# A change to a kernel

A Trainium2 kernel in raw Bass. Each change is traced through the code before it is run; then its result is given, and at the end why.

## The inputs

From the reference program:

~~~python
D_MODEL = 1024
BATCH = 1
SEQ = 256
DEPTH = 2
POOL_WINDOWS = (2, 4, 8, 16)
N_POOL_GROUPS = len(POOL_WINDOWS)
POOL_WIDTH = D_MODEL // 2
POOL_GROUP = POOL_WIDTH // N_POOL_GROUPS
RET_HEADS = 4
RET_QK_DIM = 64
RET_V_DIM = 128
RET_WIDTH = RET_HEADS * RET_V_DIM
RET_CHUNK = 128
ROPE_BASE = 10000.0
AB_SPLITS = (POOL_WIDTH,
             POOL_WIDTH + RET_HEADS * RET_QK_DIM,
             POOL_WIDTH + 2 * RET_HEADS * RET_QK_DIM,
             POOL_WIDTH + 2 * RET_HEADS * RET_QK_DIM + RET_WIDTH)
AB_IN = POOL_WIDTH + 2 * RET_HEADS * RET_QK_DIM + 2 * RET_WIDTH
AB_OUT_IN = POOL_WIDTH + RET_WIDTH
HGRN_HEADS = 8
HGRN_EXPAND = 128
HGRN_FDIM = HGRN_HEADS * HGRN_EXPAND
HGRN_V_DIM = D_MODEL // HGRN_HEADS
HGRN_CHUNK = 32
C_SPLITS = (HGRN_FDIM, 2 * HGRN_FDIM, 2 * HGRN_FDIM + D_MODEL)
C_IN = 2 * HGRN_FDIM + 2 * D_MODEL
PEER_HEADS = 8
PEER_NKEYS = 128
PEER_EXPERTS = PEER_NKEYS * PEER_NKEYS
PEER_KEY_DIM = 256
PEER_HALF = PEER_KEY_DIM // 2
def setup_inputs(seed=0):
    out = dict(first_inputs(seed))
    for name, value in second_inputs(seed + 1).items():
        if name != "x":
            out[name + "_2"] = value
    return out
def setup_inputs(seed=0):
    import zlib
    import numpy as np
    out = dict(_drawn_inputs(seed))
    spreads = {}
    factors = {'pool_scale': 3.306, 'ret_norm_g': 3.698, 'hgrn_norm_g': 4.118}
    for name, (base, spread) in spreads.items():
        noise = np.random.default_rng([zlib.crc32(name.encode()), seed]).standard_normal(out[name].shape)
        drawn = base * np.exp(spread * noise) if base else spread * noise
        out[name] = jnp.asarray(drawn.astype(out[name].dtype))
    for name, factor in factors.items():
        out[name] = (out[name] * factor).astype(out[name].dtype)
    return out
~~~

## The kernel

This version passes the check below. Parts that the changes do not touch are left out, as marked.

~~~python
from contextlib import ExitStack
import numpy as np
import concourse.bass as bass
from concourse import mybir
F32 = mybir.dt.float32
F32R = mybir.dt.float32r
BF16 = mybir.dt.bfloat16
FP16 = mybir.dt.float16
U32 = mybir.dt.uint32
ALU = mybir.AluOpType
ACT = mybir.ActivationFunctionType
AX = mybir.AxisListType.X
P = 128
D = 1024
DC = D // P
T = 256
NT = T // P
META = 16
TM = T + META
SLOTS = 3
# ... lines 21 to 23 left out
KEYS = 128
# ... lines 25 to 33 left out
GB = 16
HALF = GB // 2
PER = GB // 4
BATCHES = T // GB
# ... lines 38 to 45 stand in the diff
RH = 4
CH = 8
CCH = 32
SG, SR, SP_ = 4, 6, 64
SH = SG * SR
SW = SH * SP_
DN_ALPHA = 4.0 ** 0.25
LN_EPS = 1e-5
RMS_EPS = 1e-6
STREAM = [("ab_in", 8, "col"), ("ab_wide", 8, "wide"), ("ab_out", 8, "row"),
# ... lines 56 to 58 left out
          ("s_in", 21, "col"), ("s_gate", 12, "wide"), ("s_conv", 12, "col"), ("s_out", 16, "row"),
          ("wq2", HP, "col"), ("u2", KEYS, "col"), ("v2", KEYS, "row")]
PARTS_OF = {"ab": ("in", "wide", "out"), "c": ("in", "wide", "gate", "out"), "s": ("in", "gate", "conv", "out")}
# ... lines 62 to 69 stand in the diff
    def __add__(self, n):
        return Slab(self.base + n, self.turn)
    def __sub__(self, n):
        return Slab(self.base - n, self.turn)
    @property
    def slot(self):
        return self.base % SLOTS
    def index(self, less=0):
        n = self.base - less
        return n if self.turn is None else self.turn * SLOTS + n
    def round(self, times=1, more=0):
        n = (self.base // SLOTS) * times + more
        return n if self.turn is None else self.turn * times + n
class Batch:
    def __init__(self, base, turn=None):
        self.base, self.turn = base, turn
    def index(self):
        return self.base if self.turn is None else self.turn * TURN + self.base
    def slab(self, first, n):
        at = first + self.base * PER + n
        return Slab(at) if self.turn is None else Slab(at, self.turn * (TURN * PER // SLOTS))
class Steps:
    def __init__(self, eng, sem):
        self.eng, self.sem, self.n = eng, sem, 0
    def do(self, ins):
        ins.then_inc(self.sem, 1)
        self.n += 1
    def join(self, n=None):
        self.eng.wait_ge(self.sem, self.n if n is None else n)
class Kernel:
    def __init__(self, nc, ctx, dram, out, stages):
        self.nc, self.d, self.out = nc, dram, out
        self.stages = stages
        self.first, self.kind, self.cols_before, self.rows_before = {}, [], [0], [0]
        self.count = {}
# ... lines 105 to 119 left out
        def sem(name):
            self.sem_names.append(name)
            return ctx.enter_context(nc.semaphore(name))
# ... lines 123 to 125 left out
        self.x_hi = sb("x_hi", [P, DC, TM], F32R)
        self.x_lo = sb("x_lo", [P, DC, TM], F32R)
        self.h = sb("h_tok", [P, NT, D])
        self.big = sb("work", [P, KEYS * T])
        self.c_hi = [sb(f"c_hi{i}", [P, T], F32R) for i in range(SLOTS)]
        self.c_lo = [sb(f"c_lo{i}", [P, T], F32R) for i in range(SLOTS)]
# ... lines 132 to 139 left out
        self.gate = self.gate_all[:, 0:PARTS * T * 2].rearrange("p (b n t two) -> p b n t two", b=BATCHES, n=PARTS, t=GB)
        self.rest = self.mask2[:, :, :].rearrange("p t i -> p (t i)")[:, 0:2 * T].bitcast(F32)
        self.neg_i1 = sb("neg_i1", [P, T])
# ... lines 143 to 148 stand in the diff
        self.load = [sem(f"slab_loaded{i}") for i in range(SLOTS)]
        self.hi = [sem(f"hi_ready{i}") for i in range(SLOTS)]
        self.lo = [sem(f"lo_ready{i}") for i in range(SLOTS)]
        self.used = sem("slab_used")
# ... lines 153 to 157 left out
        self.h_back = sem("h_loaded_back")
        self.param = [sem(f"norm_param{i}_loaded") for i in range(3)]
        self.dve_step = sem("dve_step")
        self.act_step = sem("act_step")
        self.h_part = sem("h_part_ready")
# ... lines 163 to 169 stand in the diff
        self.xhi = sem("x_hi_ready")
        self.x_ready = sem("x_ready")
        self.rms_in = sem("rms_input_ready")
        self.meta_ready = sem("meta_normed")
        self.var = sem("variance_ready")
        self.sq = sem("squares_ready")
        self.std = sem("std_ready")
        self.stored = sem("output_stored")
        self.keys = sem("keys_loaded")
        self.meta = sem("meta_loaded")
# ... lines 180 to 211 left out
    def rows(self, s, more=0):
        n = self.rows_before[s.base] + more
        return n if s.turn is None else s.turn * SLOTS + n
    def parts_before(self, stage):
        return 4 * self.stages.index(stage)
# ... lines 217 to 227 left out
class Waits:
    def __init__(self, eng):
        self.eng, self.seen = eng, {}
    def next(self, sem, n=1):
        self.skip(sem, n)
        self.eng.wait_ge(sem, self.seen[sem.name])
    def skip(self, sem, n):
        self.seen[sem.name] = self.seen.get(sem.name, 0) + n
    def count(self, sem):
        return self.seen.get(sem.name, 0)
G_AT = (0, 2 * D, 4 * D)
NORMED = 6 * D
# ... lines 240 to 248 left out
def view(t, at, *shape, p=P):
    n = int(np.prod(shape))
    v = t[0:p, at:at + n]
    if len(shape) == 1:
        return v
    names = "abcd"[:len(shape)]
    sizes = dict(zip(names[1:], shape[1:], strict=True))
    return v.rearrange(f"p ({' '.join(names)}) -> p {' '.join(names)}", **sizes)
class Lay:
    def __init__(self, k, at, end=KEYS * T):
        self.k, self.at, self.end = k, at, end
# ... lines 260 to 264 left out
def slab_view(k, s):
    return (k.w_hi[s.slot][:, :].rearrange("p (c n) -> p c n", c=DC),
            k.w_lo[s.slot][:, :].rearrange("p (c n) -> p c n", c=DC))
def sync_program(k, sp):
# ... lines 269 to 272 left out
        src = k.d[name][:, n, :] if name[0] == "v" else k.d[name][n, :, :]
        sp.dma_start(k.ring[s.slot][:, :], src).then_inc(k.load[s.slot], 16)
    def stream(name, at=0, to=None):
        first = k.first[name]
        to = k.count[name] if to is None else to
# ... lines 278 to 286 left out
        src = k.d[name][i:i + 1, :]
# ... lines 288 to 297 left out
        def norm(slot, gain, bias=None):
# ... lines 299 to 332 left out
        layer = int(k.stages[n][4])
        wq, at = f"wq{layer}", SLOTS + 1
        quarters = [(t, half) for t in range(NT) for half in range(2)]
# ... lines 336 to 339 left out
        for quad in range(4):
# ... lines 341 to 344 left out
        at = 0
        for t, half in quarters:
# ... lines 347 to 351 left out
        values, at = f"v{layer}", EARLY + 6
# ... lines 353 to 361 left out
        for t, half in quarters:
# ... lines 363 to 390 left out
    for t in range(NT):
        src = view(k.big, NORMED + t * D, D) if k.stages[-1] in ("s", "peer2") else k.h[:, t, :]
        for half in range(2):
# ... lines 394 to 401 left out
def gpsimd_program(k, pool):
# ... lines 403 to 412 left out
    def peer(layer):
# ... lines 414 to 429 left out
class Tensor:
# ... lines 431 to 437 left out
    def slab_ready(self, s):
        self.pe.wait_ge(self.k.lo[s.slot], s.round(1, 1))
    def bank_free(self, s):
        k = self.k
        if s.base >= SLOTS and k.cols_before[s.base - SLOTS + 1]:
            self.pe.wait_ge(k.evac, k.cols(s - (SLOTS - 1)))
    def features(self, s, n=T, fresh=False, at=0, bank=None):
        k = self.k
        bank = k.col[s.slot] if bank is None else bank
        self.bank_free(s)
        self.slab_ready(s)
        hi, lo = slab_view(k, s)
        if fresh:
            ins = self.fresh_features(bank[:, 0:n], hi, lo, slice(at, at + n))
        else:
            for c in range(DC):
# ... lines 454 to 459 stand in the diff
        for quad, tiles in zip(quads, (3, 1), strict=True):
            w.next(k.xhi, tiles)
            for c in quad:
                pe.matmul(out, hi[:, c, :], k.x_hi[:, c, cols], start=c == 0, stop=False)
                pe.matmul(out, lo[:, c, :], k.x_hi[:, c, cols], start=False, stop=False)
        for quad in quads:
# ... lines 466 to 469 left out
    def wide(self, s, c, banks, at=0):
        k = self.k
        self.slab_ready(s)
        for t in range(NT):
            cut = slice(at + t * P, at + (t + 1) * P)
            for half in range(2):
                n = slice(half * 512, (half + 1) * 512)
# ... lines 477 to 495 stand in the diff
        k = self.k
        ones = k.ident[:, :].bitcast(BF16)
        for _ in range(n):
# ... lines 499 to 513 stand in the diff
            for c in range(DC):
                ins = pe.transpose(k.misc[:, c * META:(c + 1) * META], meta[:, c * P:(c + 1) * P],
                                   k.ident[0:META, 0:META])
# ... lines 517 to 527 stand in the diff
                ins.then_inc(k.xt, 1)
        self.keep_busy(busy[NT])
    def peer(self, layer):
        k, pe, w = self.k, self.pe, self.w
        first = k.first[f"wq{layer}"]
        q = view(k.big, QT, HP, T)
        keys = view(k.big, KEYT, HP, KEYS)
        def scores(quad):
            w.next(k.keys, 16)
            pe.wait_ge(k.evac, k.cols_before[first + 4 * quad + 4])
            for t in range(NT):
                if quad >= 2:
                    w.next(k.s_evac)
                for j in range(4):
                    hp = quad * 4 + j
# ... lines 543 to 550 stand in the diff
        for n in range(SLOTS):
            self.features(Slab(late + n))
# ... lines 553 to 557 left out
        first = late
# ... lines 559 to 568 left out
        def gates(b, late, wait=True):
            banks, _, g0 = k.gate_pass(layer, late)
            pe.wait_ge(k.oh_ready, b.index() + (g0 + 1))
            if late:
                pe.wait_ge(k.oh1_ready, b.index() + (k.scalar_onehots(layer) + 1))
            if wait:
                pe.wait_ge(k.g_used, b.index() + g0)
# ... lines 576 to 580 left out
        def gate_pass(late, slab):
            def batch(b, wait=True, to=PER):
                gates(b, late, wait)
# ... lines 584 to 594 left out
        self.row_slab(Slab(values), start=True)
        pe.wait_ge(k.evac, k.cols_before[values])
        gate_pass(True, lambda b, n: self.row_slab(b.slab(values + 1, n)))
        first = values
        self.row_slab(Slab(first + EARLY))
# ... lines 600 to 615 stand in the diff
            return self.split_matmuls(k.acc[t * 2 + half][:, :], (k.c_hi[slot][:, cut], k.c_lo[slot][:, cut]),
                                      (k.w_hi[slot][:, cols], k.w_lo[slot][:, cols]), False, n == last,
                                      skip_group_check=True)
        for n in (last - 1, last):
# ... lines 620 to 638 stand in the diff
    pe.wait_ge(k.xload, 16 * NT)
    for name in k.stages:
        if name == "s" or k.after_s(name):
            src = [view(k.big, NORMED + t * D, D) for t in range(NT)]
# ... lines 643 to 649 stand in the diff
        if name[:4] == "peer":
            e.peer(int(name[4]))
        else:
            MIXERS[name](k).tensor(e)
class Scalar:
# ... lines 655 to 657 left out
        self.own = Steps(act, k.act_step)
    def split_lead(self, s):
        k, act = self.k, self.act
        if s.turn is None and s.base >= k.total:
            return
        if s.turn is not None or s.base >= SLOTS:
            act.wait_ge(k.used, s.index(SLOTS - 1))
        act.wait_ge(k.load[s.slot], s.round(16, 16))
        act.activation(k.w_hi[s.slot][:, :], k.ring[s.slot][:, :], ACT.Copy).then_inc(k.hi[s.slot], 1)
    def column(self, s, dst, func=ACT.Copy, n=T, src=None, lead=True):
        k, act = self.k, self.act
        act.wait_ge(k.used, s.index(-1))
        src = k.col[s.slot][:, 0:n] if src is None else src(k.col[s.slot])
        act.activation(dst, src, func).then_inc(k.evac, 1)
# ... lines 672 to 676 left out
    def wide(self, last, parts, sem):
        k, act = self.k, self.act
        act.wait_ge(k.used, last + 1)
        for bank, dst, func in parts:
            act.activation(dst, bank[:, :], func).then_inc(sem, 1)
    def lead_meta(self):
        k = self.k
# ... lines 684 to 693 stand in the diff
                   .then_inc(k.xhi, 1)
    def std(self, src, dst, bias=0.0):
# ... lines 696 to 712 stand in the diff
        k, act, rows, cols = self.k, self.act, src.shape[0], src.shape[1]
        if self.w.count(k.sq):
            act.wait_ge(k.sq, self.w.count(k.sq))
        act.activation(view(k.big, JUNK, cols, p=rows), src, ACT.Square, bias=bias, accum_out=k.small[0:rows, 40 + n:41 + n])\
           .then_inc(k.sq, 1)
        self.w.skip(k.sq, 1)
    def tile_squares(self, t):
        k = self.k
        for half in range(2):
# ... lines 722 to 724 left out
    def summed_squares(self, t, last):
        k = self.k
        for half in range(2):
            if half == 0:
                self.w.next(k.tile_full)
            elif t:
                self.act.wait_ge(k.used, last + 1)
            self.square(k.acc[t * 2 + half][:, :], 2 * t + half)
        self.tile_std(t)
    def finish(self, name, end):
        k, act = self.k, self.act
        after = k.stages[k.stages.index(name) + 1:][:1]
# ... lines 737 to 741 left out
        self.split_lead(Slab(end))
        if name in RMS_AFTER:
# ... lines 744 to 778 stand in the diff
        q = view(k.big, QT, HP, T)
        scores = view(k.big, SCORES, NT, HP * KEYS)
# ... lines 781 to 789 left out
        first = k.first[f"u{layer}"]
# ... lines 791 to 807 left out
        act.activation(k.neg_i1[:, :], k.misc[:, 0:T], ACT.Copy, scale=-1.0).then_inc(k.i1_ready, 1)
        w.next(k.i1_ready)
        at = EARLY + (KEYS - EARLY) % UNROLL
# ... lines 811 to 816 left out
        def coef_lead(s):
            act.wait_ge(k.used, s.index(SLOTS - 1))
            act.activation(k.c_hi[s.slot][:, :], act_of[:, s.index(values), :], ACT.Copy).then_inc(k.coef_h, 1)
# ... lines 820 to 842 left out
        def late(n, i=None):
# ... lines 844 to 857 left out
        at = values + EARLY + SLOTS
# ... lines 859 to 875 left out
        self.half = lay(HEADS, TOPK).bitcast(U32)
        self.half_b = lay(SELS).bitcast(BF16).rearrange("p (n two) -> p n two", two=2)
        self.sums = [lay(HEADS) for _ in range(NT)]
class Vector:
    def __init__(self, k, dve):
        self.k, self.dve, self.w = k, dve, Waits(dve)
        self.own = Steps(dve, k.dve_step)
        self.peer_ends = [k.first[f"v{n}"] for n in range(3) if f"v{n}" in k.first]
    def rest_meta(self):
        k = self.k
# ... lines 886 to 964 stand in the diff
            self.rms_norm(0, 2)
            self.mean_square(1)
# ... lines 967 to 972 left out
        k, dve, own = self.k, self.dve, self.own
        slot = 0 if name == "s" else 1
# ... lines 975 to 984 left out
        self.rms_norm(0, slot, summed=True)
        self.mean_square(1, 1)
        keep(1, 1)
        self.rms_norm(1, slot, summed=True)
    def mean_square(self, t, squares=2):
        k, dve, own = self.k, self.dve, self.own
        sums = k.small[:, 40 + 2 * t:41 + 2 * t]
# ... lines 992 to 997 left out
        dve.tensor_scalar(k.small[:, 4 + t:5 + t], sums, 1.0 / D, RMS_EPS, ALU.mult, ALU.add).then_inc(k.var, 1)
    def rms_norm(self, t, slot, summed=False):
# ... lines 1000 to 1003 left out
        for half in range(2):
# ... lines 1005 to 1007 left out
            src = k.acc[t * 2 + half][:, :] if summed else k.h[:, t, cut]
# ... lines 1009 to 1036 left out
        dve, own = self.dve, self.own
# ... lines 1038 to 1053 left out
        k, dve, own = self.k, self.dve, self.own
# ... lines 1055 to 1059 left out
        halves = r.top.rearrange("p (h two) k -> p h two k", two=2)
# ... lines 1061 to 1074 left out
        for half, dst in enumerate((r.i1[t], r.i2[t])):
# ... lines 1076 to 1091 left out
    def peer(self, layer):
        k, dve, w, own = self.k, self.dve, self.w, self.own
# ... lines 1094 to 1122 left out
        def compare_i2(b, late, wait=True):
            _, at, g0 = k.gate_pass(layer, late)
# ... lines 1125 to 1130 left out
        def compare_i1(b, late):
            count = HALF if late else GB
# ... lines 1133 to 1144 left out
        def weigh(b, late):
            banks, at, g0 = k.gate_pass(layer, late)
# ... lines 1147 to 1160 left out
        compare_i2(Batch(0), 0, wait=k.gates_before(layer, 0) > 0)
# ... lines 1162 to 1165 left out
        first = k.first[f"v{layer}"]
        def early(n, i=None):
            b = Batch(n, i)
            after, pas = (Batch(n + 1, i), 0) if n + 1 < BATCHES else (Batch(0), 1)
# ... lines 1170 to 1184 left out
        def value(s):
            split_rest(k, dve, s)
            self.coef_rest(experts[:, s.index(first), :], s)
        def late(n, i=None):
# ... lines 1189 to 1196 left out
                gated(Batch(n + 1, i), 1)
            value(b.slab(first, 5))
# ... lines 1199 to 1211 stand in the diff
    e.own.join()
    e.own.do(dve.memset(k.small[:, 49:50], LN_EPS))
    dve.wait_ge(k.iota, 16)
# ... lines 1215 to 1221 stand in the diff
        else:
            MIXERS[name](k).vector(e)
            last = k.first[f"{name}_out"] + k.count[f"{name}_out"] - 1
# ... lines 1225 to 1242 stand in the diff
        if name[:4] == "peer":
            e.peer(int(name[4]))
            end = k.first[f"v{name[4]}"] + KEYS
        else:
            MIXERS[name](k).scalar(e)
            end = k.first[f"{name}_out"] + k.count[f"{name}_out"]
# ... lines 1249 to 1251 left out
class MixAB:
    HALF = 32
    PAD = 16
# ... lines 1255 to 1262 left out
        self.count = lay(POOLG, T)
# ... lines 1264 to 1266 left out
        self.gain = lay(RH * P)
# ... lines 1268 to 1277 left out
        self.stats = lay(NT, RH, 6)
        self.mean_var = lay(NT * RH, 2)
        self.var, self.std, self.inv = lay(NT * RH), lay(NT * RH), lay(NT * RH)
        self.y = lay(8, T)
    def tensor(self, e):
        k, pe, w = self.k, e.pe, e.w
        m = k.m
        first = k.first["ab_in"]
# ... lines 1286 to 1288 left out
        banks = [*k.col, k.misc]
# ... lines 1290 to 1335 left out
        first = k.first["ab_in"]
# ... lines 1337 to 1349 left out
        for pair in range(2):
# ... lines 1351 to 1356 left out
    def vector(self, e):
        k, dve, w, own = self.k, e.dve, e.w, e.own
        m = k.m
        first = k.first["ab_in"]
# ... lines 1361 to 1367 left out
        end = self.PAD + T
        for j in range(POOLG):
            for g in range(j, POOLG):
                at = self.PAD - (2 ** (g + 1) - 2 ** (j + 1))
                src = self.u if j == 0 else self.win[(j - 1) % 2]
# ... lines 1373 to 1384 left out
        for n, (half, table) in enumerate(((0, self.cos), (1, self.sin), (1, self.cos), (0, self.sin))):
# ... lines 1386 to 1417 left out
        dve.tensor_scalar(self.var, self.mean_var[:, :, 1], LN_EPS, None, ALU.add).then_inc(k.var, 1)
# ... lines 1419 to 1422 left out
        for pair in range(2):
# ... lines 1424 to 1432 left out
                   .then_inc(m["ret_y"], 1)
        for n in range(SLOTS + 1, 8):
# ... lines 1435 to 1442 stand in the diff
    OUT_AHEAD = 0
    def __init__(self, k):
# ... lines 1445 to 1451 left out
        self.gain = lay(CH)
# ... lines 1453 to 1469 left out
        self.msq, self.var, self.std, self.inv = (lay(NT * CH) for _ in range(4))
# ... lines 1471 to 1475 left out
        return sum(len(self.chunks(t)) for t, _ in self.GROUPS[:group])
    def outer_banks(self, t):
        k, (_, near, far, misc) = self.k, self.spare
# ... lines 1479 to 1484 left out
    def block(self, banks, t, h):
        n = t * CH + h
        return banks[n // 4][:, n % 4 * P:(n % 4 + 1) * P]
    def tensor(self, e):
# ... lines 1489 to 1496 stand in the diff
        def gate_slab(n):
            if n > 1:
# ... lines 1499 to 1579 left out
    def scalar(self, e):
        k, act, w = self.k, e.act, e.w
        m = k.m
        first = k.first["c_in"]
        halves = (slice(0, CH // 2), slice(CH // 2, CH))
# ... lines 1585 to 1588 left out
        def exp(dst, half, ready, scale=1.0):
# ... lines 1590 to 1650 left out
    def vector(self, e):
        k, dve, w, own = self.k, e.dve, e.w, e.own
        m = k.m
        before = k.cols_before[k.first["c_in"]]
        halves = (slice(0, CH // 2), slice(CH // 2, CH))
# ... lines 1656 to 1670 left out
        for half in halves:
# ... lines 1672 to 1679 left out
        last = self.b_last.rearrange("p h n -> p (h n)")
# ... lines 1681 to 1743 left out
        def finish(t):
            cut = slice(t * CH, (t + 1) * CH)
            w.next(m["c_msq"], 2)
            dve.tensor_scalar(self.var[:, cut], self.msq[:, cut], 1.0 / P, LN_EPS, ALU.mult, ALU.add)\
               .then_inc(k.var, 1)
# ... lines 1749 to 1780 left out
        for n in range(8):
            if n % 2 == 0:
                w.next(m["c_yT"])
            dve.wait_ge(k.evac, k.cols_before[gate + n + 1])
            yT = self.y_bank(n)[:, n % 2 * T:(n % 2 + 1) * T]
# ... lines 1786 to 1793 stand in the diff
    TAPS, SC_TAPS = 4, 3
    SC = 4
    UNIT = 3
# ... lines 1797 to 1814 left out
        self.banks = [*k.col, k.misc]
        self.seg = k.acc[0:2]
        self.pair = k.acc[2:4]
        lay = Lay(k, MIX)
        self.meta = lay(D, p=META)
# ... lines 1820 to 1822 left out
        self.after = lay(P)
        self.dt_bias, self.a_log, self.d_skip = lay(SH), lay(SH), lay(SH)
        self.gain = lay(self.XS)
# ... lines 1826 to 1834 left out
        self.sums = lay(3, NT + 1, SH)
        self.t = [lay(NT + 1, SH) for _ in range(5)]
        self.msq, self.var, self.std, self.inv = (lay(NT * SG) for _ in range(4))
# ... lines 1838 to 1853 left out
    def rows(self):
        return ((self.dt_bias, "dt_bias"), (self.a_log, "a_log"), (self.d_skip, "d_skip"))
# ... lines 1856 to 1861 left out
    def tensor(self, e):
        k, pe, w = self.k, e.pe, e.w
        m = k.m
        first = k.first["s_in"]
        before = k.cols_before[first]
# ... lines 1867 to 2020 left out
        first = k.first["s_in"]
        before = k.cols_before[first]
        last = self.TAPS - 1
# ... lines 2024 to 2105 left out
    def per_head(self, s, rows=P):
        return s.unsqueeze(2).to_broadcast([rows, s.shape[1], SP_])
    def vector(self, e):
        k, dve, w, own = self.k, e.dve, e.w, e.own
        m = k.m
        out = k.first["s_out"]
        first = k.first["s_in"]
        before = k.cols_before[first]
# ... lines 2114 to 2239 left out
        for n in range(self.SLABS + 2):
# ... lines 2241 to 2310 left out
            if n == self.SILU + 4:
                w.next(m["s_msq"], NT)
                dve.tensor_scalar(self.var, self.msq, 1.0 / self.GW, RMS_EPS, ALU.mult, ALU.add).then_inc(k.var, 1)
# ... lines 2314 to 2316 left out
            if n == 0:
                dve.wait_ge(k.used, first + 1)
                dve.tensor_copy(self.dt_rows[0:SH, :], k.col[first % SLOTS][0:SH, 0:TM]).then_inc(k.evac, 1)
# ... lines 2320 to 2325 left out
            if n == self.SLABS:
                w.next(k.std)
                dve.reciprocal(self.inv, self.std).then_inc(k.rms_in, 1)
# ... lines 2329 to 2331 left out
        for i in range(self.XS):
            s, yT = Slab(out + self.SC + i), self.banks[i // 2 % 4][:, i % 2 * T:(i % 2 + 1) * T]
            gain = self.gain[:, i:i + 1]
            if i % 2 == 0:
                w.next(m["s_yT"])
            dve.wait_ge(k.used, s.index(SLOTS - 1))
            dve.tensor_scalar(k.c_hi[s.slot][:, :], yT, gain, None, ALU.mult).then_inc(k.coef_h, 1)
# ... lines 2339 to 2346 stand in the diff
        k = Kernel(nc, ctx, dram, out, stages)
        block = ctx.enter_context(nc.Block())
        @block.sync
        def _(sp):
            sync_program(k, sp)
        @block.gpsimd
        def _(pool):
            gpsimd_program(k, pool)
        @block.scalar
        def _(act):
            scalar_program(k, act)
        @block.tensor
        def _(pe):
            tensor_program(k, pe)
        @block.vector
        def _(dve):
# ... lines 2363 to 2366 left out
def arrange(inputs):
# ... lines 2368 to 2370 left out
    half = [np.concatenate([np.arange(at + h * 64 + lo, at + h * 64 + lo + 32) for h in range(RH)])
            for lo in (0, 32) for at in (512, 768)]
# ... lines 2373 to 2400 left out
    count = np.arange(1, T + 1)
# ... lines 2402 to 2446 left out
~~~

## The check

Each version is built for the chip and then run in the instruction-level simulator with its race detector on. The run must end, and the outputs must be finite and agree with the reference within bounds. A version can fail by a data race, a semaphore race, a deadlock, NaN or inf, wrong values, a read of memory that it has not written, or a refusal by the build. The simulator fills memory that was never written with NaN and refuses most reads of bytes that still belong to an earlier tile. The race detector takes semaphore waits and drains, with what follows from them, as order. Queue order serves between TensorE's matmuls and transposes, except in the row-tile case below; on another engine it does not order a compute instruction's write after an earlier compute instruction's read, whatever the distance. It also counts as data races, when nothing orders them, two engines on one PSUM bank and 32-partition quadrant, reads included; two matmuls from different row tiles of one tiling mode into one bank and quadrant; and two Pool instructions in which different Q7 cores both read or both write the same 16 partitions, the cores being counted from each operand's start partition. A wait on an engine's compute instruction covers its earlier compute instructions. Most reads of SBUF or PSUM bytes last written under another tensor's name are refused, padding included.

## Change 1, to the kernel above

~~~diff
--- before.py
+++ after.py
@@ -38,8 +38,7 @@
 TURN = 3
 TURNS = BATCHES // TURN
 VREST = KEYS - EARLY
-ADDS = 2 * NT
-TAIL = ADDS + 2
+BANKS = 2 * NT
 assert BATCHES * PER == EARLY and BATCHES == TURN * TURNS + 1 and TURN * PER % SLOTS == 0
 assert EXP_AT % UNROLL == 0 and (VREST - SLOTS) % SLOTS == 1
 POOLG = 4
@@ -62,8 +61,19 @@
 RMS_AFTER = ("s", "peer2")
 BUSY = {"ab": (0, 0, 12), "peer0": (0, 0, 0), "c": (0, 0, 0), "peer1": (0, 0, 0), "s": (0, 0, 0), "peer2": (12, 6, 6)}
 STAGES = ("ab", "peer0", "c", "peer1", "s", "peer2")
+HALF_MAJOR = ("peer0", "c", "peer1")
+PAIRED = ("peer0", "c", "peer1", "peer2")
+ADDED_LATE = ("ab",)
 STAGE_OF = {f"{x}_{part}": x for x in ("ab", "c", "s") for part in ("in", "wide", "gate", "conv", "out")} | {
     f"{x}{n}": f"peer{n}" for x in ("wq", "u", "v") for n in range(3)}
+def half_major(name):
+    return name in HALF_MAJOR
+def quarters(name):
+    return [(n % NT, n // NT) if half_major(name) else (n // 2, n % 2) for n in range(BANKS)]
+def added_behind(back, late):
+    if late:
+        return (0, 1, 2) if back == 3 else ()
+    return {4: (0, 1), 3: (2,)}.get(back, ())
 class Slab:
     def __init__(self, base, turn=None):
         self.base, self.turn = base, turn
@@ -143,6 +153,8 @@
         self.ident = sb("ident", [P, P])
         self.iota_b = sb("iota_fp16", [P, P], FP16)
         self.small = sb("small", [P, 128])
+        self.stats = self.small[:, 64:64 + 6 * BANKS].rearrange("p (t h s) -> p t h s", t=NT, h=2)
+        self.moments = self.small[:, 96:96 + 2 * NT].rearrange("p (t s) -> p t s", t=NT)
         self.col = [ps(f"col{i}", [P, 512]) for i in range(SLOTS)]
         self.misc = ps("misc", [P, 512])
         self.acc = [ps(f"acc{i}", [P, 512]) for i in range(4)]
@@ -163,7 +175,6 @@
         self.tile_full = sem("tile_summed_in_psum")
         self.bank_done = sem("slab_added_to_bank")
         self.resid = sem("residual_in_bank")
-        self.sums = sem("row_sums_ready")
         self.half_done = sem("half_of_slab_done")
         self.mean = sem("mean_ready")
         self.xt = sem("x_transposed")
@@ -454,6 +465,27 @@
                 ins = self.split_matmuls(bank[:, 0:n], (hi[:, c, :], lo[:, c, :]),
                                          (k.x_hi[:, c, at:at + n], k.x_lo[:, c, at:at + n]), c == 0, c == DC - 1)
         ins.then_inc(k.used, 1)
+    def fresh_pair(self, s, name):
+        k, pe, w = self.k, self.pe, self.w
+        slabs = (s, s + 1)
+        quads = (range(0, DC // 2), range(DC // 2, DC))
+        parts = [(k.col[n.slot][:, 0:T], *slab_view(k, n)) for n in slabs]
+        for quad, tiles in zip(quads, (2, 2) if half_major(name) else (3, 1), strict=True):
+            w.next(k.xhi, tiles)
+            for n, (out, hi, lo) in zip(slabs, parts, strict=True):
+                if quad.start == 0:
+                    self.bank_free(n)
+                    self.slab_ready(n)
+                for c in quad:
+                    pe.matmul(out, hi[:, c, :], k.x_hi[:, c, 0:T], start=c == 0, stop=False)
+                    pe.matmul(out, lo[:, c, :], k.x_hi[:, c, 0:T], start=False, stop=False)
+        w.next(k.x_ready, 2)
+        for out, hi, _ in parts:
+            for c in range(DC):
+                if out is parts[0][0] and c == DC // 2:
+                    w.next(k.x_ready, 2)
+                ins = pe.matmul(out, hi[:, c, :], k.x_lo[:, c, 0:T], start=False, stop=c == DC - 1)
+            ins.then_inc(k.used, 1)
     def fresh_features(self, out, hi, lo, cols):
         k, pe, w = self.k, self.pe, self.w
         quads = (range(0, DC // 2), range(DC // 2, DC))
@@ -477,19 +509,19 @@
                 ins = self.split_matmuls(banks[t * 2 + half][:, :], (k.x_hi[:, c, cut], k.x_lo[:, c, cut]),
                                          (k.w_hi[s.slot][:, n], k.w_lo[s.slot][:, n]), c == 0, c == DC - 1)
         ins.then_inc(k.used, 1)
-    def rows(self, s, y_hi, y_lo, start, stop, mark=None):
+    def rows(self, s, y_hi, y_lo, start, stop, marks=(), holds=()):
         k = self.k
         self.slab_ready(s)
         for t in range(NT):
             for half in range(2):
                 bank = t * 2 + half
-                if mark and bank == mark - 1:
+                if bank in holds:
                     self.w.next(k.resid)
                 cut, n = slice(t * P, (t + 1) * P), slice(half * 512, (half + 1) * 512)
                 ins = self.split_matmuls(k.acc[t * 2 + half][:, :], (y_hi[:, cut], y_lo[:, cut]),
                                          (k.w_hi[s.slot][:, n], k.w_lo[s.slot][:, n]), start, stop,
                                          skip_group_check=True)
-                if bank == mark and bank < ADDS - 1:
+                if bank in marks:
                     ins.then_inc(k.bank_done, 1)
         ins.then_inc(k.used, 1)
     def keep_busy(self, n):
@@ -499,15 +531,16 @@
             self.pe.matmul(k.col[2][:, 0:2 * P], ones[:, 0:P], ones, start=True, stop=True)
     def while_normed(self, before_s):
         k = self.k
-        self.keep_busy(6 if before_s else 8)
+        self.keep_busy(8)
         self.w.next(k.mean, 2)
-        self.keep_busy(8)
+        self.keep_busy(4)
         if before_s:
+            self.keep_busy(10)
             self.w.next(k.rms_in)
             self.keep_busy(14)
             self.w.next(k.rms_in, 2)
             self.keep_busy(12)
-    def transpose_x(self, src, meta, parts, busy, normed):
+    def transpose_x(self, name, src, meta, parts, busy, normed):
         k, pe = self.k, self.pe
         if meta is not None:
             self.w.next(k.meta_ready)
@@ -517,11 +550,13 @@
             ins.then_inc(k.xt, 1)
         if normed:
             self.while_normed(meta is not None)
-        for t in range(NT):
-            self.keep_busy(busy[t])
-            for half in range(2):
+        for n, (t, half) in enumerate(quarters(name)):
+                if half_major(name):
+                    self.keep_busy(8 if n == 1 else 0)
+                elif half == 0:
+                    self.keep_busy(busy[t])
                 if parts:
-                    pe.wait_ge(k.h_part, parts - 4 + 2 * t + half + 1)
+                    pe.wait_ge(k.h_part, parts - 4 + n + 1)
                 for c in range(4):
                     ins = pe.transpose(k.acc[t * 2 + half][:, c * P:(c + 1) * P],
                                        src[t][:, (4 * half + c) * P:(4 * half + c + 1) * P], k.ident[:, :])
@@ -543,8 +578,10 @@
                     ins = pe.matmul(k.acc[(2 * quad + t) % 4][:, j * KEYS:(j + 1) * KEYS], q[:, hp, t * P:(t + 1) * P],
                                     keys[:, hp, :], start=True, stop=True)
                 ins.then_inc(k.s_full, 1)
+        self.fresh_pair(Slab(first), f"peer{layer}")
         for n in range(HP):
-            self.features(Slab(first + n), fresh=n == 0)
+            if n > 1:
+                self.features(Slab(first + n))
             if n in SCORES_AFTER:
                 scores(SCORES_AFTER.index(n))
         late = first + HP
@@ -600,16 +637,19 @@
         with pe.Fori(0, VREST // SLOTS - 2) as i:
             for p in range(SLOTS):
                 self.row_slab(Slab(first + EARLY + 1 + p, i))
-        self.row_tail(first + KEYS)
-    def row_slab(self, s, start=False, stop=False, mark=None):
+        self.row_tail(first + KEYS, first + KEYS - 6)
+    def row_slab(self, s, start=False, stop=False, marks=(), holds=()):
         k = self.k
         self.pe.wait_ge(k.coef[s.slot], k.rows_in_slot(s, 1))
-        self.rows(s, k.c_hi[s.slot], k.c_lo[s.slot], start, stop, mark)
-    def row_tail(self, end, begun=0):
+        self.rows(s, k.c_hi[s.slot], k.c_lo[s.slot], start, stop, marks, holds)
+    def row_tail(self, end, begin, late=False):
         k, pe = self.k, self.pe
         last = end - 1
-        for bank in range(begun, ADDS):
-            self.row_slab(Slab(end - TAIL + bank), mark=bank)
+        held = 0
+        for n in range(begin, end - 2):
+            marks, back = added_behind(end - n, late), end - n
+            self.row_slab(Slab(n), marks=marks, holds=range(held, 2 if back == 3 and not late else held))
+            held = 2 if back == 3 and not late else held
         def part(n, t, half):
             slot = n % SLOTS
             cut, cols = slice(t * P, (t + 1) * P), slice(half * 512, (half + 1) * 512)
@@ -620,19 +660,23 @@
             pe.wait_ge(k.coef[n % SLOTS], k.rows_in_slot(Slab(n), 1))
             self.slab_ready(Slab(n))
             for half in range(2):
+                if held < 2:
+                    self.w.next(k.resid)
+                    held += 1
                 ins = part(n, 0, half)
         ins.then_inc(k.tile_full, 1)
         for half in range(2):
-            if half:
-                self.w.next(k.resid)
+            self.w.next(k.resid)
             part(last - 1, 1, half).then_inc(*((k.used, 1) if half else (k.half_done, 1)))
             part(last, 1, half).then_inc(*((k.used, 1) if half else (k.tile_full, 1)))
     def row_stage(self, name, count, at=0, to=None):
-        for n in range(at, count - TAIL if to is None else to):
-            mark = n - (count - TAIL)
-            self.row_slab(Slab(self.k.first[name] + n), n == 0, mark=mark if mark >= 0 else None)
+        late = name[:-4] in ADDED_LATE
+        first = self.k.first[name]
+        begin = count - 3 if late else count - 4
+        for n in range(at, begin if to is None else to):
+            self.row_slab(Slab(first + n), n == 0)
         if to is None:
-            self.row_tail(self.k.first[name] + count, max(0, at - (count - TAIL)))
+            self.row_tail(first + count, first + begin, late)
 def tensor_program(k, pe):
     e = Tensor(k, pe)
     pe.wait_ge(k.const, 16)
@@ -643,7 +687,7 @@
         else:
             src = [k.h[:, t, :] for t in range(NT)]
         meta = view(k.big, NORMED + 2 * D, D, p=META) if name == "s" else None
-        e.transpose_x(src, meta, k.parts_before(name), BUSY[name], name in ("peer0", "c", "peer1", "s"))
+        e.transpose_x(name, src, meta, k.parts_before(name), BUSY[name], name in ("peer0", "c", "peer1", "s"))
         if name == "s":
             e.w.next(k.xhi)
             e.w.next(k.x_ready)
@@ -684,10 +728,9 @@
         self.w.next(k.xt)
         self.act.activation(k.x_hi[:, :, 0:META], k.misc[:, 0:DC * META].rearrange("p (c t) -> p c t", c=DC),
                             ACT.Copy).then_inc(k.xhi, 1)
-    def lead_x(self, tiles, at=0, halves=(0, 1)):
+    def lead_x(self, parts, at=0):
         k, act, w = self.k, self.act, self.w
-        for t in tiles:
-            for half in halves:
+        for t, half in parts:
                 w.next(k.xt)
                 act.activation(k.x_hi[:, 4 * half:4 * half + 4, at + t * P:at + (t + 1) * P],
                                k.acc[t * 2 + half][:, :].rearrange("p (c t) -> p c t", c=4), ACT.Copy)\
@@ -696,17 +739,11 @@
         k, act = self.k, self.act
         self.w.next(k.var)
         act.activation(dst, src, ACT.Sqrt, bias=bias).then_inc(k.std, 1)
-    def row_sum(self, t, half):
-        k, n = self.k, 2 * t + half
-        if half == 0:
-            self.w.next(k.tile_full)
-        self.act.activation(view(k.big, NORMED + n * 512, 512), k.acc[n][:, :], ACT.Copy,
-                            accum_out=k.small[:, 16 + n:17 + n]).then_inc(k.sums, 1)
-    def centred_squares(self, t):
+    def deviation(self, t):
         k = self.k
         self.w.next(k.mean)
-        for half in range(2):
-            self.square(k.acc[t * 2 + half][:, :], 2 * t + half, bias=k.small[:, 20 + t:21 + t])
+        self.act.activation(k.small[:, 8 + t:9 + t], k.moments[:, t, 1:2], ACT.Sqrt, bias=k.small[:, 49:50])\
+            .then_inc(k.std, 1)
     def tile_std(self, t, bias=0.0):
         self.std(self.k.small[:, 4 + t:5 + t], self.k.small[:, 8 + t:9 + t], bias)
     def square(self, src, n, bias=0.0):
@@ -744,35 +781,23 @@
             for t in range(NT):
                 self.summed_squares(t, end - 1)
             if after:
-                self.lead_x([0])
+                parts = quarters(after[0])
                 self.split_lead(Slab(end + 1))
-                self.lead_x([1])
+                self.lead_x(parts[0:2])
+                self.lead_x(parts[2:4])
                 self.split_lead(Slab(end + 2))
             return
-        eps = k.small[:, 49:50]
-        self.row_sum(0, 0)
-        self.row_sum(0, 1)
-        self.centred_squares(0)
-        self.tile_std(0, eps)
-        self.row_sum(1, 0)
-        act.wait_ge(k.used, end)
-        self.row_sum(1, 1)
+        self.deviation(0)
+        self.split_lead(Slab(end + 1))
+        self.deviation(1)
+        self.split_lead(Slab(end + 2))
         if after != ("s",):
-            self.centred_squares(1)
-            self.tile_std(1, eps)
-            self.split_lead(Slab(end + 1))
-            self.lead_x([0])
-            self.lead_x([1])
-            self.split_lead(Slab(end + 2))
+            self.lead_x(quarters(after[0]))
         else:
-            self.centred_squares(1)
-            self.tile_std(1, eps)
-            for n in range(1, SLOTS):
-                self.split_lead(Slab(end + n))
             self.lead_meta()
             for t in range(NT):
                 self.tile_squares(t)
-            self.lead_x(range(NT), at=META)
+            self.lead_x(quarters("s"), at=META)
     def peer(self, layer):
         k, act, w = self.k, self.act, self.w
         first = k.first[f"wq{layer}"]
@@ -886,79 +911,92 @@
         self.w.next(k.xhi)
         self.dve.tensor_tensor(k.x_lo[:, :, 0:META], k.misc[:, 0:DC * META].rearrange("p (c t) -> p c t", c=DC),
                                k.x_hi[:, :, 0:META].bitcast(F32), ALU.subtract).then_inc(k.x_ready, 1)
-    def rest_x(self, at=0, lead=None):
+    def rest_x(self, name, at=0, lead=None):
         k, dve, w = self.k, self.dve, self.w
         before = w.count(k.xhi)
         for half in range(2):
             for t in range(NT):
-                dve.wait_ge(k.xhi, before + (3 if half == 0 and t else 2 * t + half + 1))
+                dve.wait_ge(k.xhi, before + quarters(name).index((t, half)) + 1)
                 cut = (slice(None), slice(4 * half, 4 * half + 4), slice(at + t * P, at + (t + 1) * P))
                 dve.tensor_tensor(k.x_lo[cut], k.acc[t * 2 + half][:, :].rearrange("p (c t) -> p c t", c=4),
                                   k.x_hi[cut].bitcast(F32), ALU.subtract).then_inc(k.x_ready, 1)
                 if lead is not None and half == 0 and t == NT - 1:
                     split_rest(k, dve, lead)
         w.skip(k.xhi, 4)
-    def residual(self, bank, last, alpha):
+    def residual(self, banks, last, alpha):
         k, dve = self.k, self.dve
-        if last - KEYS + 1 in self.peer_ends and bank == 0:
-            self.w.next(k.h_back, 64)
-        if bank < ADDS - 1:
-            self.w.next(k.bank_done)
-        else:
-            dve.wait_ge(k.used, last - 1)
-        t, half = divmod(bank, 2)
-        acc, h = k.acc[bank][:, :], k.h[:, t, half * 512:(half + 1) * 512]
-        dve.scalar_tensor_tensor(acc, h, alpha, acc, ALU.mult, ALU.add).then_inc(k.resid, 1)
+        for bank in banks:
+            if last - KEYS + 1 in self.peer_ends and bank == 0:
+                self.w.next(k.h_back, 64)
+            if bank < BANKS - 1:
+                self.w.next(k.bank_done)
+            else:
+                dve.wait_ge(k.used, last - 1)
+            t, half = divmod(bank, 2)
+            acc, h = k.acc[bank][:, :], k.h[:, t, half * 512:(half + 1) * 512]
+            dve.scalar_tensor_tensor(acc, h, alpha, acc, ALU.mult, ALU.add).then_inc(k.resid, 1)
     def inverse_std(self, t):
         k, dve = self.k, self.dve
         self.w.next(k.std)
         self.own.do(dve.reciprocal(k.small[:, 12 + t:13 + t], k.small[:, 8 + t:9 + t]))
         self.own.join()
-    def layer_norm(self, slot, last, rms_next):
-        k, dve, own = self.k, self.dve, self.own
-        w = self.w
+    def layer_norm(self, slot, last, after):
+        k, dve, w, own = self.k, self.dve, self.w, self.own
+        rms_next = after == "s"
         gain, bias = view(k.big, G_AT[slot], D), view(k.big, G_AT[slot] + D, D)
-        own.join()
-        def minus_mean(t):
-            w.next(k.sums, 2 if t == 0 else 2)
-            dve.tensor_scalar(k.small[:, 20 + t:21 + t], k.small[:, 16 + 2 * t:17 + 2 * t],
-                              k.small[:, 17 + 2 * t:18 + 2 * t], -1.0 / D, ALU.add, ALU.mult).then_inc(k.mean, 1)
+        first = half_major(after)
+        def stats(t, half):
+            if half == 0:
+                w.next(k.tile_full)
+            elif t:
+                dve.wait_ge(k.used, last + 1)
+            own.do(dve.bn_stats(k.stats[:, t, half, :], k.acc[t * 2 + half][:, :]))
+        def moments(t):
+            own.join()
+            dve.bn_aggr(k.moments[:, t, :], k.stats[:, t, :, :].rearrange("p h s -> p (h s)")).then_inc(k.mean, 1)
         def centre(t, half):
-            if half == 0:
-                w.next(k.mean)
-                w.next(k.sq)
-            cut = slice(half * 512, (half + 1) * 512)
-            own.do(dve.scalar_tensor_tensor(k.h[:, t, cut], k.acc[t * 2 + half][:, :], k.small[:, 20 + t:21 + t],
-                                            gain[:, cut], ALU.add, ALU.mult))
+            dve.wait_ge(k.mean, means + t + 1)
+            acc = k.acc[t * 2 + half][:, :]
+            own.do(dve.scalar_tensor_tensor(acc, acc, k.moments[:, t, 0:1], gain[:, half * 512:(half + 1) * 512],
+                                            ALU.subtract, ALU.mult))
             return own.n
-        def variance(t):
-            w.next(k.sq)
-            dve.tensor_scalar(k.small[:, 4 + t:5 + t], k.small[:, 40 + 2 * t:41 + 2 * t],
-                              k.small[:, 41 + 2 * t:42 + 2 * t], 1.0 / D, ALU.add, ALU.mult).then_inc(k.var, 1)
         def inverse(t):
             w.next(k.std)
             own.do(dve.reciprocal(k.small[:, 12 + t:13 + t], k.small[:, 8 + t:9 + t]))
             return own.n
-        def scale(t, half, after):
+        def scale(t, half, ready):
             cut = slice(half * 512, (half + 1) * 512)
-            own.join(after)
-            dve.scalar_tensor_tensor(k.h[:, t, cut], k.h[:, t, cut], k.small[:, 12 + t:13 + t], bias[:, cut],
-                                     ALU.mult, ALU.add).then_inc(k.rms_in if rms_next else k.h_part, 1)
-        minus_mean(0)
-        w.skip(k.tile_full, 2)
+            own.join(ready)
+            dve.scalar_tensor_tensor(k.h[:, t, cut], k.acc[t * 2 + half][:, :], k.small[:, 12 + t:13 + t],
+                                     bias[:, cut], ALU.mult, ALU.add).then_inc(k.rms_in if rms_next else k.h_part, 1)
+        means = w.count(k.mean)
+        w.skip(k.mean, NT)
+        stats(0, 0)
+        stats(0, 1)
+        moments(0)
+        stats(1, 0)
         w.next(k.param[slot], 32)
         centre(0, 0)
-        variance(0)
-        centre(0, 1)
         ready = inverse(0)
+        stats(1, 1)
+        moments(1)
         scale(0, 0, ready)
-        minus_mean(1)
-        scale(0, 1, ready)
-        centre(1, 0)
-        variance(1)
-        centre(1, 1)
+        if first:
+            centre(1, 0)
+            ready = centre(0, 1)
+            ready = inverse(1)
+            scale(1, 0, ready)
+            done = centre(1, 1)
+            scale(0, 1, ready)
+            scale(1, 1, done)
+            w.skip(k.h_part, 4)
+            return
+        done = centre(0, 1)
+        ready = centre(1, 0)
+        scale(0, 1, done)
         ready = inverse(1)
         scale(1, 0, ready)
+        ready = centre(1, 1)
         if rms_next:
             self.mean_square(0)
             scale(1, 1, ready)
@@ -1199,13 +1237,16 @@
             value(b.slab(first, 6))
         gate_pass(late)
         at = first + EARLY + SLOTS
-        with dve.Fori(0, (VREST - SLOTS - ADDS) // SLOTS) as i:
+        with dve.Fori(0, (VREST - SLOTS) // SLOTS - 1) as i:
             for p in range(SLOTS):
                 value(Slab(at + p, i))
         alpha = 1.0 if f"peer{layer}" in RMS_AFTER else DN_ALPHA
-        for bank in range(ADDS):
-            value(Slab(first + KEYS - ADDS + bank))
-            self.residual(bank, first + KEYS - 1, alpha)
+        for n in (KEYS - 4, KEYS - 3):
+            value(Slab(first + n))
+        self.residual((0, 1), first + KEYS - 1, alpha)
+        for n in (KEYS - 2, KEYS - 1):
+            value(Slab(first + n))
+        self.residual((2, 3), first + KEYS - 1, alpha)
 def vector_program(k, dve):
     e = Vector(k, dve)
     e.own.do(dve.memset(k.small[:, :], 1.0))
@@ -1215,7 +1256,7 @@
     e.own.do(dve.tensor_copy(k.iota_b[:, :], view(k.big, JUNK, P)))
     dve.wait_ge(k.xload, 16 * NT)
     for name in k.stages:
-        e.rest_x(META if name == "s" else 0, lead=Slab(0) if name == k.stages[0] else None)
+        e.rest_x(name, META if name == "s" else 0, lead=Slab(0) if name == k.stages[0] else None)
         if name[:4] == "peer":
             e.peer(int(name[4]))
             last = k.first[f"v{name[4]}"] + KEYS - 1
@@ -1225,18 +1266,18 @@
         if name in RMS_AFTER:
             e.finish_rms(name, last)
         else:
-            before_s = name == "peer1"
-            if before_s:
+            after = k.stages[k.stages.index(name) + 1]
+            if after == "s":
                 e.norm_meta()
-            e.layer_norm({"ab": 0, "c": 2}.get(name, 1), last, before_s)
+            e.layer_norm({"ab": 0, "c": 2}.get(name, 1), last, after)
 def scalar_program(k, act):
     e = Scalar(k, act)
     act.wait_ge(k.dve_step, 1)
     act.activation(k.small[:, 46:47], k.small[:, 47:48], ACT.Copy)
-    e.lead_x([0])
-    e.lead_x([1], halves=[0])
+    parts = quarters(k.stages[0])
+    e.lead_x(parts[0:3])
     e.split_lead(Slab(0))
-    e.lead_x([1], halves=[1])
+    e.lead_x(parts[3:4])
     for n in range(1, SLOTS):
         e.split_lead(Slab(n))
     for name in k.stages:
@@ -1435,8 +1476,7 @@
             if n % 2 == 0:
                 w.next(m["y_ready"])
             e.coef(self.y[:, n, :], Slab(out + n))
-            if n >= 8 - ADDS:
-                e.residual(n - (8 - ADDS), out + 7, DN_ALPHA)
+        e.residual(range(BANKS), out + 7, DN_ALPHA)
 class MixC:
     CONSTS = 4
     PER_TILE = P // CCH
@@ -1489,8 +1529,9 @@
         k, pe, w = self.k, e.pe, e.w
         m = k.m
         first = k.first["c_in"]
-        for n in range(16):
-            e.features(Slab(first + n), fresh=n == 0)
+        e.fresh_pair(Slab(first), "c")
+        for n in range(2, 16):
+            e.features(Slab(first + n))
         def wide(*chunks):
             for c in chunks:
                 e.wide(Slab(first + 16 + c), c, k.acc)
@@ -1786,8 +1827,8 @@
             own.do(dve.scalar_tensor_tensor(yT, yT, self.gain[:, n:n + 1], self.g[:, n, :], ALU.mult, ALU.mult))
             own.join()
             e.coef(yT, Slab(out + n))
-            if n >= 8 - ADDS:
-                e.residual(n - (8 - ADDS), out + 7, DN_ALPHA)
+            if n >= 6:
+                e.residual(range(2 * n - 12, 2 * n - 10), out + 7, DN_ALPHA)
 class MixS:
     XS = SW // P
     CONVS = XS + 2 * SG
@@ -2339,8 +2380,9 @@
             dve.wait_ge(k.coef_h, k.rows(s, 1))
             dve.scalar_tensor_tensor(k.c_lo[s.slot][:, :], yT, gain, k.c_hi[s.slot][:, :].bitcast(F32),
                                      ALU.mult, ALU.subtract).then_inc(k.coef[s.slot], 1)
-            if i >= self.XS - ADDS:
-                e.residual(i - (self.XS - ADDS), out + 15, 1.0)
+            pair = 2 * (i - (self.XS - 2))
+            if pair >= 0:
+                e.residual(range(pair, pair + 2), out + 15, 1.0)
 MIXERS = {"ab": MixAB, "c": MixC, "s": MixS}
 def build(nc, dram, out, stages):
     with ExitStack() as ctx:
~~~

### Trace

1. The hunks in diff order.
 - Constants: ADDS and TAIL become BANKS; helpers `half_major`, `quarters` and `added_behind` appear.
 - Kernel: `stats` views small[64:88] and `moments` views small[96:100]; semaphore `sums` goes.
 - Tensor: `fresh_pair` opens two col banks together; `rows` takes marks and holds; busy counts change; `transpose_x` follows `quarters(name)`.
 - `row_tail` and `row_stage`: new schedule for bank_done and resid.
 - Scalar: `lead_x` takes parts; `row_sum` and `centred_squares` go, `deviation` comes; `finish` is reordered.
 - Vector: `rest_x`, `residual` over several banks, `layer_norm` by bn_stats and bn_aggr, centring in place in acc.
 - Peer value loop, MixAB, MixC and MixS: new places for residual; MixC uses `fresh_pair`.

2. Space and operands. The views end at columns 88 and 100 of 128; the printed scalar columns lie at 4 to 49. `memset(k.small[:, :], 1.0)` writes them all. bn_stats reads one 512-wide PSUM bank. The centring has one PSUM tensor input, acc, with gain in SBUF, and writes fp32 to PSUM. This respects the PSUM page of the Trainium skill: at most one tensor input from PSUM, 4-byte writes. Legal.

3. Does the peer value count still add up? VREST is 64. DVE loops (64-3)//3 - 1 = 19 turns, 57 slabs from EARLY+3 = 67 to 123, then 124 to 127. PE loops 64//3 - 2 = 19 turns from 65, so 65 to 121, then `row_tail` begins at KEYS-6 = 122. Both reach 127.

4. Can the early tail deadlock? Slabs 122 and 123 have back 6 and 5, with no marks. Slab 124, back 4, marks banks 0 and 1. Slab 125, back 3, has holds range(0,2), so PE waits for resid twice, and marks bank 2. DVE forms values 124 and 125, then adds banks 0 and 1, needing of PE's slabs only slab 124. It then forms 126 and 127, the latter needing slab 124's slot, and adds bank 2 on bank_done 3 and bank 3 on `k.used >= last - 1`, which is slab 125 finished. PE takes both remaining resid waits before tile 1. No cycle. MixC (n = 6, 7) and MixS (slabs 14, 15) have the same shape, with tails starting at 4 and 12.

5. The late tail of ab: slab 5 marks banks 0, 1, 2. Slab 6 waits for resid before half 0 and half 1, and `held` reaches 2. Tile 1 takes two more. DVE does all four additions after coef 7, which needs only slab 4's slot. Four resid increments, four waits.

6. `quarters` against its consumers. Half-major order is (0,0),(1,0),(0,1),(1,1). In the `first` branch scale runs in that order, so h_part n+1 releases exactly the bank that PE transposes over. `rest_x` waits 1,2,3,4 there and 1,3,2,4 otherwise. `fresh_pair` takes xhi (2,2) or (3,1), and x_ready 2 then 2. Its two accumulation groups sit in different banks, so neither start clears the other's bits. Where GpSimd splits slab first+1 is in left-out lines.

7. `layer_norm` ordering. stats(0,0) waits for tile_full; moments(0) joins both stats; centre(0,0) waits for that mean, so the in-place write follows the reads. stats(1,1) waits for `last + 1`, when every matmul is done. ACT's `deviation` waits for mean and signals std, which inverse awaits. Every scale joins the count of its centring. This chain holds.

8. Removed blocks and the waits that went with them. The k.sums waits go with their increments in the printed code. ACT and DVE both lose four sq counts per layer norm, ACT by square's skip and DVE by centre and variance. var loses two on both sides. For mean, ACT still takes two through `deviation`, PE two through `while_normed`, and DVE skips NT. These agree.

9. tile_full is the remaining one. PE increments it twice per `row_tail`, in every stage. DVE formerly had `w.skip(k.tile_full, 2)` and now takes two `w.next(k.tile_full)` in stats; its count agrees. On ACT the old `row_sum` had `if half == 0: self.w.next(k.tile_full)`, called for (0,0) and (1,0), so ACT's counter grew by 2 in each of ab, peer0, c and peer1. `row_sum` is deleted. `deviation` has only `self.w.next(k.mean)`, and the new `finish` contains no skip of tile_full. Lines 737 to 741 are left out but the same in both versions. A skip there would have been counted on top of `row_sum`'s two in the passing version and made its later waits too high.

10. Does ACT still use that counter? Yes: in stages s and peer2, `summed_squares` does `self.w.next(k.tile_full)` at half 0 of each tile. `Waits.next` waits for seen + 1. Before the change, s waited for 9 and 10, and peer2 for 11 and 12. Now s waits for 1 and 2, and peer2 for 3 and 4. By s's tail the semaphore already stands at 8, from four stages of two. Both waits of s pass at once.

11. Could another wait hold ACT back? Just before, `self.split_lead(Slab(end))` waits for used >= end-2, meaning slab end-3 finished, and for the ring load. `square` waits only on ACT's own sq count. So `square(k.acc[0])` may run while PE executes slabs end-2 and end-1 into acc[0] and acc[1], which `row_tail` closes only with `ins.then_inc(k.tile_full, 1)`. Slab end-3 being finished says nothing of these later writes. For t = 1 half 0, acc[2] is likewise read with tile_full >= 2 already met. Only acc[3] keeps a real guard, `k.used` at last + 1.

12. Consequence. ACT reads acc[0] while nothing orders it against PE's matmuls into the same bank and quadrants. The PSUM page of the Trainium skill calls two engines on one bank and quadrant at once a collision, with no arbitration. The partial sums of squares would also give a wrong RMS, so wrong values would follow. There is no hang, since the waits became too weak rather than too strong.

13. Weighing. The tails, quarter orders and in-place centring close. ACT's lost tile_full counts leave the RMS squares at the end of s, and again in peer2, unordered against PE on every schedule. The detector should report that at stage s before outputs are compared. Forecast: a data race on the acc banks.

Verdict before the run: it fails with a data race (chance of passing: 4 in 100).

### Result

The version failed with a data race.

~~~text
PsumBankConflict: PSUM bank conflict (core 0): Activation READ(acc0) and the earlier PE WRITE(acc0) both use PSUM bank 4, partitions 0-31, and nothing orders them: the earlier instruction is PE instruction #14988 and engine Activation is only synchronized with PE instructions through #14985.
Prior Instruction I-14562 :  PE Matmult out=[dt.float32@acc0_set:[[512, 128], [1, 512]]] in=[dt.float32r@w_hi1_set:[[1024, 128], [1, 512]], dt.float32r@c_lo1_set:[[256, 128], [1, 128]]] start_tensor_calc=False stop_tensor_calc=False tile_size=(128, 128) tile_position=(0, 0) 
Current Instruction I-4439 : ACT Activation wait:S[squares_ready]>=5 out=[dt.float32@work_set+9216:[[32768, 128], [1, 512]], dt.float32@small_set+40:[[128, 128], [1, 1]]] in=[dt.float32@acc0_set:[[512, 128], [1, 512]], 0, 1, 0] func=ActivationFunctionType.Square  update:S[squares_ready]++1
~~~

## Trying a fix

Steps 9 to 11 found this fault. The Square that waits for `squares_ready` at 5 reads acc0 while Activation is ordered only through PE #14985, short of the write #14988: `summed_squares` uses a `tile_full` count that deleting `row_sum` left eight too low. ACT must count both increments per layer norm again.

~~~diff
--- before.py
+++ after.py
@@ -742,4 +742,5 @@
     def deviation(self, t):
         k = self.k
+        self.w.skip(k.tile_full, 1)
         self.w.next(k.mean)
         self.act.activation(k.small[:, 8 + t:9 + t], k.moments[:, t, 1:2], ACT.Sqrt, bias=k.small[:, 49:50])\
~~~

`deviation` runs twice in each of ab, peer0, c and peer1, so ACT enters stage s with a count of 8 and waits for 9 and 10, then 11 and 12 in peer2. PE makes exactly twelve increments, so no wait is unreachable. A skip emits no instruction, so no new wait can block the layer norms. The remaining risk is a second fault that the first one hid in s, peer2 or left-out lines; the printed counts of the other semaphores agree. Chance of passing: 88 in 100.

The patched version passed the check.

The run confirms that two skipped counts in each of the four layer-norm stages restore ACT's guard in s and peer2; it was a simulator run, and the patched version was not run on a chip. The patch cures the fault. It adds no instruction, gives up no overlap beyond the one that was the race, and keeps the whole change. The passing run tests the hunks together, none alone, and the printed code shows no other place to mend.

## Why change 1 failed

The rule is the detector's: two engines on one PSUM bank and quadrant need an order, reads included. The Trainium skill's PSUM page gives the hardware side: such accesses are not arbitrated. Before the change, the two counts that `row_sum` took per layer norm made `self.w.next(k.tile_full)` in `summed_squares` a real wait for PE's last writes. A chip could collide or square an unfinished sum (not run).

The trace in hindsight. Steps 9 to 11 decided it, and the message bears them out.

Step 4 is wrong in one detail: PE takes the last two resid waits one before each half of tile 1, not both before tile 1. Step 9 rested in part on left-out lines, those between `after = k.stages[...]` and `self.split_lead(Slab(end))`. The one-line repair settles that doubt, since nothing there made up the count. Step 6 left one place to unseen lines, where GpSimd splits slab first+1; the patched version runs through it without a deadlock. That version shares the tails, quarter orders and in-place centring of steps 3 to 7, so the simulator accepts those. The early waits that step 10 gives for peer2 have the same cause and are gone with the repair.

To carry over. When a change deletes a helper that advances a per-engine running wait count, find every later `next` on that semaphore in the same engine and recount it, because a count left too low passes early instead of hanging.
